# A change to a kernel

A Trainium2 kernel in Tile for eight cores. Each change is traced through the code before it is run; then its result is given, and at the end why.

## The inputs

From the reference program:

~~~python
D_MODEL = 1024
BATCH = 1
SEQ = 512
DEPTH = 2
N_A = DEPTH // 2
N_B = DEPTH - N_A
CONV_WIDTH = 31
N_HEADS = 8
HEAD_DIM = 64
V_DIM = 2 * HEAD_DIM
QK_WIDTH = 2 * N_HEADS * HEAD_DIM
V_WIDTH = N_HEADS * V_DIM
N_BUCKETS = 32
MAX_DISTANCE = 128
Q_BLOCK = 128
N_EXPERTS = 16
N_GROUPS = 4
EXPERTS_PER_GROUP = N_EXPERTS // N_GROUPS
TOP_K = 2
D_EXPERT = 512
ALPHA = (2.0 * DEPTH) ** 0.25
BETA = (8.0 * DEPTH) ** -0.25
LN_EPS = 1e-5
kernel_name = "yoco_conformer_diffattn_grouped_moe"
_drawn_inputs = setup_float32
def setup_float32(seed: int = 0) -> dict:
    key = jax.random.key(0)
    ks = jax.random.split(key, 32)
    nrm = jax.random.normal
    D, f32 = D_MODEL, jnp.float32
    w_kv_k = nrm(ks[9], (D, QK_WIDTH), f32) * D ** -0.5
    w_kv_v = nrm(ks[10], (D, V_WIDTH), f32) * D ** -0.5 * BETA
    return {
        "x": nrm(ks[0], (BATCH, SEQ, D), f32),
        "a_w_pw1": nrm(ks[1], (N_A, D, 2 * D), f32) * D ** -0.5,
        "a_b_pw1": 0.02 * nrm(ks[2], (N_A, 2 * D), f32),
        "a_w_dw": nrm(ks[3], (N_A, CONV_WIDTH, D), f32) * CONV_WIDTH ** -0.5,
        "a_b_dw": 0.02 * nrm(ks[4], (N_A, D), f32),
        "a_ln_g": 1.0 + 0.02 * nrm(ks[5], (N_A, D), f32),
        "a_ln_b": 0.02 * nrm(ks[6], (N_A, D), f32),
        "a_w_pw2": nrm(ks[7], (N_A, D, D), f32) * D ** -0.5 * BETA,
        "a_b_pw2": 0.02 * nrm(ks[8], (N_A, D), f32),
        "w_kv": jnp.concatenate([w_kv_k, w_kv_v], axis=1),
        "b_w_q": nrm(ks[11], (N_B, D, QK_WIDTH), f32) * D ** -0.5,
        "b_lambda": 0.1 * nrm(ks[12], (N_B, 4, HEAD_DIM), f32),
        "b_subln_g": 1.0 + 0.02 * nrm(ks[13], (N_B, V_DIM), f32),
        "b_w_o": nrm(ks[14], (N_B, V_WIDTH, D), f32) * V_WIDTH ** -0.5 * BETA,
        "rel_bias": 0.5 * nrm(ks[15], (N_BUCKETS, N_HEADS), f32),
        "ln_mix_g": 1.0 + 0.02 * nrm(ks[16], (DEPTH, D), f32),
        "ln_mix_b": 0.02 * nrm(ks[17], (DEPTH, D), f32),
        "ln_ffn_g": 1.0 + 0.02 * nrm(ks[18], (DEPTH, D), f32),
        "ln_ffn_b": 0.02 * nrm(ks[19], (DEPTH, D), f32),
        "router_w": nrm(ks[20], (D, N_EXPERTS), f32) * D ** -0.5,
        "router_bias": 0.01 * nrm(ks[21], (N_EXPERTS,), f32),
        "moe_w_gate": nrm(ks[22], (DEPTH, N_EXPERTS, D, D_EXPERT), f32) * D ** -0.5,
        "moe_w_up": nrm(ks[23], (DEPTH, N_EXPERTS, D, D_EXPERT), f32) * D ** -0.5,
        "moe_w_down": nrm(ks[24], (DEPTH, N_EXPERTS, D_EXPERT, D), f32) * D_EXPERT ** -0.5 * BETA,
    }
def setup_float32(seed=0):
    import zlib
    import numpy as np
    out = dict(_drawn_inputs(seed))
    spreads = {}
    factors = {'a_b_pw1': 3.638, 'b_subln_g': 4.482}
    for name, (base, spread) in spreads.items():
        noise = np.random.default_rng([zlib.crc32(name.encode()), seed]).standard_normal(out[name].shape)
        drawn = base * np.exp(spread * noise) if base else spread * noise
        out[name] = __import__('jax').numpy.asarray(drawn.astype(out[name].dtype))
    for name, factor in factors.items():
        out[name] = (out[name] * factor).astype(out[name].dtype)
    return out
def setup_inputs():
    return {k: jnp.asarray(v).astype(jnp.bfloat16) for k, v in setup_float32(0).items()}
~~~

## The kernel

This version passes the check below. Parts that the changes do not touch are left out, as marked.

~~~python
import math
import numpy as np
import ml_dtypes
from concourse import mybir
import concourse.bass as bass
BF = mybir.dt.bfloat16
F32 = mybir.dt.float32
I32 = mybir.dt.int32
ALU = mybir.AluOpType
ACTF = mybir.ActivationFunctionType
AX = mybir.AxisListType
ENG = mybir.EngineType
GROUPS = [list(range(8))]
EPS = 1e-5
ALPHA = 4.0 ** 0.25
LAM_INIT = 0.8 - 0.6 * math.exp(-0.3)
CW = 31
def input_shard_spec():
    c8 = ("core_a", "core_b", "hbm")
    return {
        "a_w_dw": (None, None, c8),
        "a_b_dw": (None, c8),
        "moe_w_gate": (None, c8, None, None),
        "moe_w_up": (None, c8, None, None),
        "moe_w_down": (None, c8, None, None),
    }
def _bucket(n):
    n = np.maximum(n, 0)
    nf = np.maximum(n, 1).astype(np.float32)
    large = 16 + (np.log(nf / np.float32(16)) / np.float32(math.log(8.0)) * np.float32(16)).astype(np.int32)
    large = np.minimum(large, 31)
    return np.where(n < 16, n, large)
def _consts():
    p = np.arange(128)
    ident = np.eye(128, dtype=np.float32)
    flip = ident[:, ::-1].copy()
    iota = np.tile(p[None, :], (128, 1)).astype(np.float32)
    tri = np.zeros((128, 128), np.float32)
    for t in range(128):
        for k in range(64):
            if k < t % 64:
                tri[k, t] = 1.0
            elif k == t % 64:
                tri[k, t] = -512.0
    oh = np.zeros((128, 384), np.float32)
    rel = 255 - np.arange(384)
    b = _bucket(rel)
    for j in range(384):
        if rel[j] >= 0:
            oh[b[j], j] += 1.0
            oh[31, j] -= 1.0
    id2 = (p[:, None] % 64 == np.arange(64)[None, :]).astype(np.float32)
    cb = np.concatenate([ident, id2, flip, iota, tri, oh], axis=1).astype(ml_dtypes.bfloat16)
    mp = (p[:, None] % 64 == p[None, :] % 64).astype(np.float32) / -1024.0
    j = np.arange(4)[None, :]
    e = np.arange(4)[:, None]
    ntie = np.where(j < e, -1e-30, np.where(j > e, 0.0, 1e-30)).astype(np.float32).reshape(1, 16)
    cf = np.concatenate([ident, mp, np.tile(ntie, (128, 1))], axis=1).astype(np.float32)
    return cb, cf
def kernel(tc, ins, outs):
    nc = tc.nc
    PE, DVE, ACT, POOL, SP = nc.tensor, nc.vector, nc.scalar, nc.gpsimd, nc.sync
    cb_np, cf_np = _consts()
    cb_d = nc.inline_tensor(cb_np, name="const_bf")
    cf_d = nc.inline_tensor(cf_np, name="const_f32")
    rv_d = nc.dram_tensor("rvec_scratch", [1, 384], BF)
    with tc.sbuf_pool(name="w", bufs=1) as wp, tc.sbuf_pool(name="a", bufs=1) as ap, \
            tc.sbuf_pool(name="t", bufs=2) as tp, tc.psum_pool(name="ps", bufs=7) as pp, tc.psum_pool(name="pj", bufs=1) as pj, \
            tc.manual_schedule(engines={ENG.PE, ENG.Activation, ENG.DVE, ENG.SP}):
        def bank(dt=F32):
            return pp.tile([128, 512 if dt == F32 else 1024], dt, tag="ps", name="ps")
        def coll(*parts, **kw):
            with tc.collective(replica_groups=GROUPS, shared_outs=[o for o, _ in parts], sems=len(parts)) as cc:
                incs = [cc.remote_dma_broadcast_einops(o, i, remote_sem=recv, **kw) for recv, (o, i) in zip(cc.sems, parts)]
                for recv, inc, (o, _) in zip(cc.sems, incs, parts):
                    cc.wait_inc(recv, inc, acquire=[o])
        def after(dma, ins):
            tc.add_manual_dep(dma.ins, ins.ins.name, mybir.DependencyInfo(mybir.DependencyClass.Sync, mybir.DependencyReason.DATA),
                              reason="bulk load stays behind the exchange")
        def rsqrt(out, v, n):
            va = tp.tile([128, n], F32, name="rq_a")
            vb = tp.tile([128, n], F32, name="rq_b")
            t = tp.tile([128, n], F32, name="rq_t")
            DVE.tensor_scalar(out.bitcast(I32), v.bitcast(I32), -0.5, float(0x5F1FFFF9), ALU.mult, ALU.add)
            DVE.tensor_scalar(va[:], v, -0.703952253, None, ALU.mult)
            DVE.tensor_scalar(vb[:], v, -0.5, None, ALU.mult)
            for w, c in ((va, 0.703952253 * 2.38924456), (vb, 1.5)):
                if n == 1:
                    DVE.scalar_tensor_tensor(t[:], out, w[:], out, ALU.mult, ALU.mult)
                else:
                    DVE.tensor_tensor(t[:], out, out, ALU.mult)
                    DVE.tensor_tensor(t[:], t[:], w[:], ALU.mult)
                DVE.scalar_tensor_tensor(out, t[:], c, out, ALU.add, ALU.mult)
        cb = wp.tile([128, 960], BF, name="cb")
        cf = wp.tile([128, 272], F32, name="cf")
        ident, id2 = cb[:, 0:128], cb[:, 128:192]
        flip, iota, tri = (cb[:, 192 + i * 128:320 + i * 128] for i in range(3))
        oh = cb[0:32, 576:960]
        identf = cf[:, 0:128]
        mpair = cf[:, 128:256]
        ntie = cf[:, 256:272]
        rows = wp.tile([64, 128], BF, name="rows")
        rows2 = wp.tile([48, 128], BF, name="rows2")
        junk = wp.tile([128, 512], BF, name="junk")
        wpa = wp.tile([128, 8, 128], BF, tag="wq", name="wpa")
        wpg = wp.tile([128, 8, 128], BF, tag="wk", name="wpg")
        xT = wp.tile([128, 8, 512], BF, tag="x8", name="xT")
        NR = 32 + 2 + 1
        for hf in range(2):
            SP.dma_start_transpose(out=xT[:, :, hf * 256:(hf + 1) * 256], in_=ins["x"][0, hf * 256:(hf + 1) * 256, :])
        pida = ACT.partition_id()
        w1 = ins["a_w_pw1"][0, :, :].rearrange("(k p) c -> p k c", p=128)
        DVE.memset(junk[:], 0.0)
        DVE.memset(rows[0:32, :], 0.0)
        ACT.dma_start(out=wpg[:], in_=w1[:, :, bass.ds(pida * 128 + 1024, 128)])
        POOL.dma_start(out=cb[:, 0:192], in_=cb_d[:, 0:192])
        POOL.dma_start(out=rows[0:31, :], in_=ins["a_w_dw"][0, :, :])
        POOL.dma_start(out=rows[34:35, :], in_=ins["a_b_dw"][:, :])
        ACT.dma_start(out=rows[32:34, :], in_=ins["a_b_pw1"][0, :].rearrange("(j c) -> j c", j=2)[:, bass.ds(pida * 128, 128)])
        ACT.dma_start(out=wpa[:], in_=w1[:, :, bass.ds(pida * 128, 128)])
        actw = wp.tile([128, 1], F32, name="actw")
        DVE.memset(actw[:], 0.0)
        ACT.activation(actw[:], actw[:], ACTF.Tanh)
        ACT.dma_start(out=cb[:, 192:960], in_=cb_d[:, 192:960])
        wp2 = wp.tile([128, 8, 1024], BF, tag="wbig", name="wp2")
        w2v = ins["a_w_pw2"][0, :, :].rearrange("(k p) c -> p k c", p=128)
        for q in range(2):
            SP.dma_start(out=wp2[:, q * 4:(q + 1) * 4, :], in_=w2v[:, q * 4:(q + 1) * 4, :])
        pid = SP.partition_id()
        for i, nm in enumerate(("ln_mix_g", "ln_mix_b")):
            SP.dma_start(out=rows2[i * 16:(i + 1) * 16, :], in_=ins[nm][:, :].rearrange("l (k p) -> (l k) p", k=8))
        for i, nm in enumerate(("a_ln_g", "a_ln_b")):
            SP.dma_start(out=rows2[32 + i * 8:40 + i * 8, :], in_=ins[nm][0, :].rearrange("(k p) -> k p", k=8))
        SP.dma_start(out=cf[:], in_=cf_d[:, :])
        xh = wp.tile([128, 512], BF, name="xh")
        for h in range(2):
            SP.dma_start(out=xh[h * 64:(h + 1) * 64, :], in_=ins["x"][0, bass.ds(pid * 64, 64), h * 512:(h + 1) * 512])
        def bvec(src, name, dep=None):
            t = wp.tile([128, 512], BF, name=name)
            for h in range(2):
                d = SP.dma_start(out=t[h * 64:(h + 1) * 64, :], in_=src[h * 512:(h + 1) * 512].unsqueeze(0).broadcast_to((64, 512)))
                if dep is not None:
                    after(d, dep)
            return t
        wrb = wp.tile([128, 8, 16], BF, name="wrb")
        SP.dma_start(out=wrb[:], in_=ins["router_w"][:, :].rearrange("(k p) e -> p k e", p=128))
        bp2 = bvec(ins["a_b_pw2"][0, :], "bp2")
        lnw = {}
        def lnvec(nm, l, dep=None):
            lnw[nm, l] = (bvec(ins[nm + "_g"][l, :], f"{nm}g{l}", dep), bvec(ins[nm + "_b"][l, :], f"{nm}b{l}", dep))
        rbb = wp.tile([64, 16], BF, name="rbb")
        relb = wp.tile([32, 1], BF, name="relb")
        lamt = wp.tile([128, 4, 64], BF, name="lamt")
        sgb = wp.tile([128, 128], BF, name="sgb")
        def early_loads(dep):
            lnvec("ln_mix", 0, dep)
            after(SP.dma_start(out=rbb[:], in_=ins["router_bias"][:].unsqueeze(0).broadcast_to((64, 16))), dep)
        def side_loads():
            SP.dma_start(out=relb[:], in_=ins["rel_bias"][:, bass.ds(pid, 1)])
            SP.dma_start(out=lamt[:].rearrange("p a b -> p (a b)"), in_=ins["b_lambda"][0, :, :].rearrange("a b -> (a b)").unsqueeze(0).broadcast_to((128, 256)))
            SP.dma_start(out=sgb[:], in_=ins["b_subln_g"][0, :].unsqueeze(0).broadcast_to((128, 128)))
        mw = {}
        def moe_load(l, e, which, dep=None, halves=(0, 1)):
            for nm in which:
                key = {"g": "moe_w_gate", "u": "moe_w_up", "d": "moe_w_down"}[nm]
                if (l, e, nm) not in mw:
                    mw[l, e, nm] = wp.tile([128, 4, 1024] if nm == "d" else [128, 8, 512], BF, tag=f"w{nm}{e}", name=f"w{nm}")
                t = mw[l, e, nm]
                for q in halves:
                    n = t.shape[1] // 2
                    d = SP.dma_start(out=t[:, q * n:(q + 1) * n, :],
                                     in_=ins[key][l, e, :, :].rearrange("(k p) c -> p k c", p=128)[:, q * n:(q + 1) * n, :])
                    if dep is not None:
                        after(d, dep)
        onesm = wp.tile([128, 128], BF, name="onesm")
        DVE.memset(onesm[:], 1.0 / 1024.0)
        ones1 = wp.tile([64, 128], BF, name="ones1")
        DVE.memset(ones1[:], 1.0)
        c8t = wp.tile([64, 128], BF, name="c8t")
        DVE.memset(c8t[:], 8.0)
        onesf = wp.tile([128, 64], F32, name="onesf")
        POOL.memset(onesf[:], 1.0)
        jps = pj.tile([128, 512], F32, name="jps")
        def warm(n):
            for _ in range(n):
                PE.matmul(jps[:], junk[:, 0:128], junk[:], start=True, stop=True)
        warm(11)
        cv = wp.tile([128, NR], F32, name="cv")
        hb = wp.tile([128, 33], F32, name="hb")
        dg = ap.tile([128, 2, 16, 64], BF, tag="Pm", name="dg")
# ... lines 191 to 205 left out
        G = [wp.tile([128, 32 + 512], BF, name=f"G{g}") for g in range(2)]
        for g in range(2):
            POOL.memset(G[g][:, 0:32], 0.0)
        def pw1(hf, w):
            p = bank()
            for k in range(8):
                PE.matmul(p[:, 0:256], w[:, k, :], xT[:, k, hf * 256:(hf + 1) * 256], start=k == 0, stop=k == 7)
            return p
        pgs_ = [pw1(0, wpg)]
        channel_vectors()
        pas_ = [pw1(0, wpa)]
        pgs_.append(pw1(1, wpg))
        pas_.append(pw1(1, wpa))
        for hf in range(2):
            pg, pa = pgs_[hf], pas_[hf]
            th = tp.tile([128, 256], F32, name="th")
            ACT.activation(th[:], pg[:, 0:256], ACTF.Tanh, bias=hb[:, 32:33], scale=0.5)
            aa = tp.tile([128, 256], F32, name="aa")
            ACT.activation(aa[:], pa[:, 0:256], ACTF.Identity, bias=ba)
            o = 32 + hf * 256
            lo, hi = slice(0, 64), slice(64, 128)
# ... lines 227 to 230 left out
        hc = ap.tile([128, 512], BF, name="hc")
# ... lines 232 to 240 left out
        wrf = wp.tile([128, 8, 16], F32, name="wrf")
# ... lines 242 to 244 left out
        gbc = wp.tile([128, 48], F32, name="gbc")
        DVE.tensor_copy(gbc[:], prw[:, 0:48])
        gw = wp.tile([128, 4, 8, 16], F32, name="gw")
        gws = wp.tile([128, 64], F32, name="gws")
        uc = wp.tile([64, 64], F32, name="uc")
        def router_gain():
            for i in range(4):
                POOL.tensor_tensor(gw[:, i], wrf[:], gbc[:, i * 8:(i + 1) * 8].unsqueeze(2).broadcast_to((128, 8, 16)), ALU.mult)
            DVE.tensor_reduce(gws[:].rearrange("p (i e) -> p i e", i=4), gw[:].rearrange("p i k e -> p i e k"), AX.X, ALU.add)
        def router_rows():
            puc = bank()
            PE.matmul(puc[0:64, 0:64], onesf[:], gws[:], start=True, stop=True)
            DVE.tensor_copy(uc[:], puc[0:64, 0:64])
        hr = ap.tile([128, 8, 64], BF, name="hr")
        with tc.issue_after(gcopy.ins):
            coll((hr[:], hc[:].rearrange("p (s f) -> p s f", s=8)), rearrange="R p S f -> S p R f")
        hsq = ap.tile([128, 8, 64], BF, name="hsq")
        hsq_i = DVE.tensor_tensor(hsq[:], hr[:], hr[:], ALU.mult)
# ... lines 263 to 273 left out
        msq = ap.tile([128, 64], F32, name="msq")
        ACT.activation(msq[:], pst[:, 0:64], ACTF.Square)
        mv = ap.tile([128, 64], F32, name="mvc")
        DVE.tensor_copy(mv[:], pst[:, 0:64])
        z = ap.tile([128, 8, 64], F32, tag="x3", name="z")
# ... lines 279 to 282 left out
        nv = ap.tile([128, 64], F32, name="nvc")
        DVE.scalar_tensor_tensor(nv[:], pst[:, 64:128], EPS, msq[:], ALU.add, ALU.subtract)
        rsd = ap.tile([128, 64], F32, name="rsd")
        rsqrt(rsd[:], nv[:], 64)
        zt = ap.tile([128, 8, 64], F32, tag="x2", name="zt")
        hn = ap.tile([128, 8, 64], BF, name="hn")
# ... lines 289 to 296 left out
        res1 = ap.tile([128, 512], F32, tag="res1", name="res1")
        DVE.scalar_tensor_tensor(res1[:], xh[:], ALPHA, bp2[:], ALU.mult, ALU.add)
        with tc.issue_after(zi.ins):
            router_gain()
        def proj_h(src, w):
            ps = bank()
            for k in range(8):
                for h in range(2):
                    PE.matmul(ps[h * 64:(h + 1) * 64, :], src[:, k, :], w[:, k, h * 512:(h + 1) * 512], start=k == 0, stop=k == 7)
            return [ps[:, 0:256], ps[:, 256:512]]
        def ln_h(pc, psc, resid, rsc, gb, name, router=None, heat=0):
            y = tp.tile([128, 512], F32, name="y")
            st = [tp.tile([128, 2], F32, name=f"st{i}") for i in range(2)]
            sq = tp.tile([128, 512], BF, name="sq")
            for c in range(2):
                cs = slice(c * 256, (c + 1) * 256)
                if rsc is None:
                    DVE.scalar_tensor_tensor(y[:, cs], pc[c], psc, resid[:, cs], ALU.mult, ALU.add, accum_out=st[0][:, c:c + 1])
                else:
                    DVE.scalar_tensor_tensor(y[:, cs], resid[:, cs], rsc, pc[c], ALU.mult, ALU.add, accum_out=st[0][:, c:c + 1])
                ACT.activation(sq[:, cs], y[:, cs], ACTF.Square, accum_out=st[1][:, c:c + 1])
            if router == 0:
                router_rows()
            if router is not None:
                ptr = bank()
                for j in range(4):
                    PE.transpose(ptr[:, j * 128:(j + 1) * 128], y[:, j * 128:(j + 1) * 128], identf)
                xtf = ap.tile([128, 4, 128], F32, tag="res1", name="xtf")
                ACT.copy(xtf[:].rearrange("p a b -> p (a b)"), ptr[:])
            p2 = bank()
            for c in range(2):
                for i in range(2):
                    PE.matmul(p2[:, i:i + 1], mpair, st[i][:, c:c + 1], start=c + i == 0, stop=c == 1, skip_group_check=True)
            t = tp.tile([128, 512], F32, name="lt")
            nm = tp.tile([128, 1], F32, name="lnm")
            ms = tp.tile([128, 1], F32, name="lms")
            var = tp.tile([128, 1], F32, name="var")
            rs = tp.tile([128, 1], F32, name="rs")
            DVE.tensor_copy(nm[:], p2[:, 0:1])
            DVE.tensor_scalar(ms[:], p2[:, 0:1], p2[:, 0:1], EPS, ALU.mult, ALU.subtract)
            DVE.scalar_tensor_tensor(var[:], p2[:, 1:2], -1.0, ms[:], ALU.mult, ALU.subtract)
            for c in range(2 if router is not None else 1):
                cs = slice(c * 256, (c + 1) * 256)
                ACT.activation(t[:, cs], y[:, cs], ACTF.Identity, bias=nm[:])
                POOL.tensor_tensor(t[:, cs], t[:, cs], gb[0][:, cs], ALU.mult)
            rsqrt(rs[:], var[:], 1)
            if router is None:
                DVE.scalar_tensor_tensor(t[:, 256:512], y[:, 256:512], nm[:], gb[0][:, 256:512], ALU.add, ALU.mult)
            if heat:
                warm(heat)
            nl = None
            if router is not None:
                pl = bank()
                for k in range(8):
                    h, j = divmod(k, 4)
                    PE.matmul(pl[0:64, 0:16], xtf[:, j, h * 64:(h + 1) * 64], gw[:, router, k, :], start=k == 0, stop=k == 7)
                warm(19)
                nl = tp.tile([64, 16], F32, name="nl")
                DVE.scalar_tensor_tensor(nl[:], uc[:, router * 16:(router + 1) * 16], nm[0:64, :], pl[0:64, 0:16], ALU.mult, ALU.add)
                DVE.scalar_tensor_tensor(nl[:], nl[:], rs[0:64, :], uc[:, (router + 2) * 16:(router + 3) * 16], ALU.mult, ALU.add)
            xb = ap.tile([128, 512], BF, tag="xb", name="xb")
            for c in range(2):
                DVE.scalar_tensor_tensor(xb[:, c * 256:(c + 1) * 256], t[:, c * 256:(c + 1) * 256], rs[:], gb[1][:, c * 256:(c + 1) * 256], ALU.mult, ALU.add)
            def fp32():
                x = ap.tile([128, 512], F32, tag=name, name=name)
                DVE.scalar_tensor_tensor(x[:], t[:], rs[:], gb[1][:], ALU.mult, ALU.add)
                return x
            return xb, fp32, nl
        def late_loads(dep):
            wqv = ins["b_w_q"][0, :, :].rearrange("(k p) c -> p k c", p=128)
            wkv = ins["w_kv"][:, :].rearrange("(k p) c -> p k c", p=128)
            L["wo"] = wp.tile([128, 8, 1024], BF, tag="wbig", name="wo")
            for n in ("wq", "wk", "wv"):
                L[n] = wp.tile([128, 8, 128], BF, tag=n, name=n)
            L["lnf0"] = lnvec("ln_ffn", 0)
            for s in range(2):
                after(SP.dma_start(out=L["wq"][:, :, s * 64:(s + 1) * 64], in_=wqv[:, :, bass.ds(pid * 64 + s * 512, 64)]), dep)
                after(SP.dma_start(out=L["wk"][:, :, s * 64:(s + 1) * 64], in_=wkv[:, :, bass.ds(pid * 64 + s * 512, 64)]), dep)
            after(SP.dma_start(out=L["wv"][:], in_=wkv[:, :, bass.ds(pid * 128 + 1024, 128)]), dep)
            for q in range(2):
                after(SP.dma_start(out=L["wo"][:, q * 4:(q + 1) * 4, :],
# ... lines 378 to 380 left out
        L = {}
        A = {}
        def attn_prep():
            prv = bank()
            PE.matmul(prv[0:1, 0:384], relb[:], oh, start=True, stop=True)
            rvec = wp.tile([1, 384], BF, name="rvec")
# ... lines 387 to 389 left out
            bt = [wp.tile([128, 128], BF, name=f"bt{i}") for i in range(2)]
# ... lines 391 to 393 left out
            sel2 = wp.tile([2, 2, 128], BF, name="sel2")
            for s in range(2):
                DVE.tensor_copy(sel2[:, s, :], ident[0:2, s:s + 1].broadcast_to((2, 128)))
            lp = wp.tile([128, 2, 64], F32, name="lp")
            l4 = lamt[:].rearrange("p (a b) f -> p a b f", b=2)
            DVE.tensor_tensor(lp[:], l4[:, :, 0, :], l4[:, :, 1, :], ALU.mult)
            ls = wp.tile([128, 2], F32, name="ls")
            DVE.tensor_reduce(ls[:], lp[:], AX.X, ALU.add)
            ACT.activation(ls[:], ls[:], ACTF.Exp)
            lam = wp.tile([128, 1], F32, name="lam")
            DVE.tensor_tensor(lam[:], ls[:, 0:1], ls[:, 1:2], ALU.subtract)
            DVE.tensor_scalar(lam[:], lam[:], LAM_INIT, None, ALU.add)
            sg = wp.tile([128, 128], F32, name="sg")
            DVE.tensor_scalar(sg[:], sgb[:], 1.0 - LAM_INIT, None, ALU.mult)
            A.update(bt=bt, sel2=sel2, lam=lam, sg=sg)
        def moe(xb, fp32, nl, l):
            xg = wp.tile([128, 8, 512], BF, tag="x8", name="xg")
            gsnd = ap.tile([64, 8, 2], F32, name=f"gsnd{l}")
            grcv = ap.tile([64, 8, 2], F32, name=f"grcv{l}")
            with tc.collective(replica_groups=GROUPS, shared_outs=[xg[:], grcv[:]], sems=2) as cc:
                xsem, gsem = cc.sems
                xinc = cc.remote_dma_broadcast_einops(xg[:], xb[:], remote_sem=xsem, repeat="R p f -> S p R f")
                ex = tp.tile([64, 16], F32, name="ex")
                ACT.activation(ex[:], nl[:], ACTF.Exp, scale=-1.0)
                DVE.tensor_scalar(ex[:], ex[:], 1.0, None, ALU.add)
                aff = tp.tile([64, 16], F32, name="aff")
                DVE.reciprocal(aff[:], ex[:])
                sel = tp.tile([64, 16], F32, name="sel")
                DVE.tensor_tensor(sel[:], aff[:], rbb[:], ALU.add)
                s4 = sel[:].rearrange("p (g e) -> p g e", g=4)
                dd = tp.tile([64, 4, 4, 4], F32, name="dd")
# ... lines 425 to 427 left out
                rank = tp.tile([64, 16], F32, name="rank")
                DVE.tensor_reduce(rank[:].rearrange("p (g e) -> p g e", g=4), dd[:], AX.X, ALU.add)
                s2 = tp.tile([64, 16], F32, name="s2")
                DVE.scalar_tensor_tensor(s2[:], rank[:], 1.5, sel[:], ALU.is_lt, ALU.mult)
                gsc = tp.tile([64, 4], F32, name="gsc")
                DVE.tensor_reduce(gsc[:], s2[:].rearrange("p (g e) -> p g e", g=4), AX.X, ALU.add)
                gd = tp.tile([64, 4, 4], F32, name="gd")
                DVE.tensor_tensor(gd[:], gsc[:].unsqueeze(1).broadcast_to((64, 4, 4)), gsc[:].unsqueeze(2).broadcast_to((64, 4, 4)), ALU.subtract)
                DVE.tensor_tensor(gd[:], gd[:], nt, ALU.is_gt)
                gr = tp.tile([64, 4], F32, name="gr")
                DVE.tensor_reduce(gr[:], gd[:], AX.X, ALU.add)
                afs = tp.tile([64, 16], F32, name="afs")
                DVE.scalar_tensor_tensor(afs[:], rank[:], 1.5, aff[:], ALU.is_lt, ALU.mult)
                g0 = tp.tile([64, 16], F32, name="g0")
                gs = tp.tile([64, 1], F32, name="gs")
# ... lines 443 to 445 left out
                DVE.tensor_scalar(gsnd[:].rearrange("p s e -> p (s e)"), g0[:], gs[:], None, ALU.mult)
                ginc = cc.remote_dma_broadcast_einops(grcv[:], gsnd[:], remote_sem=gsem, rearrange="R p S f -> S p R f")
                cc.wait_inc(gsem, ginc, acquire=[grcv[:]])
                cc.wait_inc(xsem, xinc, acquire=[xg[:]])
            x = fp32()
            mk = ap.tile([64, 8, 2], BF, tag="mk", name="mk")
# ... lines 452 to 464 left out
            pos = ap.tile([128, 16], F32, tag="pos", name="pos")
            DVE.tensor_copy(pos[:], ppos[:, 0:16])
            ghl = ap.tile([64, 8, 2, 2], BF, tag="ghl", name="ghl")
# ... lines 468 to 470 left out
            cm = ap.tile([128, 1], F32, tag="cm", name="cm")
            ci = ap.tile([1, 1], I32, name=f"ci{l}")
            dsn = [ap.tile([128, 8, 256], BF, tag=f"dsn{c}", name="dsn") for c in range(2)]
            def one_pass(q):
                pq = pos
                if q:
                    pq = tp.tile([128, 16], F32, name="posq")
                    DVE.tensor_scalar(pq[:], pos[:], -128.0 * q, None, ALU.add)
                Pm = ap.tile([128, 8, 2, 128], BF, tag="Pm", name="Pm")
# ... lines 480 to 491 left out
                xgt = ap.tile([128, 8, 256], BF, tag="xgt", name="xgt")
# ... lines 493 to 506 left out
                for e in range(2):
# ... lines 508 to 517 left out
                    t1 = tp.tile([128, 512], F32, name="t1")
                    ACT.activation(t1[:], pg[:], ACTF.Tanh, scale=0.5)
                    DVE.scalar_tensor_tensor(t1[:], t1[:], 1.0, pg[:], ALU.add, ALU.mult)
                    h_ = ap.tile([128, 4, 128], BF, tag=f"hm{e}", name=f"hm{e}")
                    DVE.tensor_tensor(h_[:].rearrange("p a b -> p (a b)"), t1[:], pu[:], ALU.mult)
                    hm.append(h_)
                if tail:
                    ht = tail_hidden(xt)
# ... lines 526 to 532 left out
                        PE.transpose(ppt[:, e * 512 + r * 64:e * 512 + (r + 1) * 64], Pm[0:64, r, e, :], ident[0:64, 0:64])
                gsl0 = tp.tile([128, 4], F32, name="gsl0")
                DVE.tensor_copy(gsl0[:], pgs[:, 0:4])
                gsl = ap.tile([128, 2], F32, tag="gsl", name="gsl")
                DVE.tensor_tensor(gsl[:], gsl0[:, 0:4:2], gsl0[:, 1:4:2], ALU.add)
                DVE.tensor_scalar(gsl[:], gsl[:], 0.5, None, ALU.mult)
                PT = ap.tile([128, 2, 8, 64], BF, tag="PT", name="PT")
                DVE.tensor_copy(PT[:].rearrange("p e r t -> p (e r t)"), ppt[:])
                if tail:
                    gst, PTt = tail_slots(Pt)
                ys = []
                for e in range(2):
                    wd = mw[l, e, "d"]
                    y_ = ap.tile([128, 1024], BF, tag=f"ym{e}", name=f"ym{e}")
                    py = [bank() for _ in range(2)]
                    for dt in range(4):
                        for h in range(2):
                            PE.matmul(py[h][:], hm[e][:, dt, :], wd[:, dt, h * 512:(h + 1) * 512], start=dt == 0, stop=dt == 3)
                    DVE.tensor_scalar(y_[:, 512:1024], py[1][:], gsl[:, e:e + 1], None, ALU.mult)
                    ACT.activation(y_[:, 0:512], py[0][:], ACTF.Copy, scale=gsl[:, e:e + 1])
                    ys.append(y_)
                    if tail and e == 0:
                        hT = tail_turn(ht)
                if tail:
                    yt = tail_down(hT, gst)
                parts = [(PT[:, e], ys[e]) for e in range(2)] + ([(PTt[:], yt)] if tail else [])
                def comb(pc, c, s2_, n):
                    P_, y_ = parts[n]
                    for s in range(2):
                        for h in range(2):
                            PE.matmul(pc[h * 64:(h + 1) * 64, s * 256:(s + 1) * 256], P_[:, s2_ * 2 + s, :],
                                      y_[:, h * 512 + c * 256:h * 512 + (c + 1) * 256], start=n == 0 and s == 0, stop=n == len(parts) - 1, skip_group_check=True)
                for c in range(2):
                    pcs = []
                    for s2_ in range(4):
                        pcs.append(bank())
                        if c == 0:
                            comb(pcs[s2_], c, s2_, 0)
                    for s2_ in range(4):
                        for n in range(1 - c, len(parts)):
                            comb(pcs[s2_], c, s2_, n)
                        dst = dsn[c][:, s2_ * 2:s2_ * 2 + 2, :].rearrange("p a b -> p (a b)")
                        if q:
                            DVE.tensor_tensor(dst, pcs[s2_][:], dst, ALU.add)
                        else:
                            (DVE.tensor_copy if s2_ % 2 else ACT.copy)(dst, pcs[s2_][:])
            def tail_onehot(base):
                pq = tp.tile([128, 16], F32, name="posq")
                DVE.tensor_scalar(pq[:], pos[:], -float(base), None, ALU.add)
                Pm = ap.tile([128, 8, 2, 64], BF, tag="Pm2", name="Pm2")
                for r in range(0, 8, 4):
                    DVE.tensor_tensor(Pm[:, r:r + 4].rearrange("p r e s -> p (r e) s"), iota[:, 0:64].unsqueeze(1).broadcast_to((128, 8, 64)),
                                      pq[:, 2 * r:2 * r + 8].unsqueeze(2).broadcast_to((128, 8, 64)), ALU.is_equal)
                return Pm
            def tail_gather(Pm):
                gb = [bank() for _ in range(2)]
                for r in range(8):
                    for j in range(4):
                        for h in range(2):
                            PE.matmul(gb[h][:, j * 128:(j + 1) * 128], xg[h * 64:(h + 1) * 64, r, j * 128:(j + 1) * 128],
                                      Pm[h * 64:(h + 1) * 64, r, :, :].rearrange("p e s -> p (e s)"),
                                      start=(r == 0 and j == 0), stop=r == 7, skip_group_check=True)
                xgt = ap.tile([128, 8, 128], BF, tag="xgt2", name="xgt2")
                for h in range(2):
                    dst = xgt[:, h * 4:(h + 1) * 4, :].rearrange("p a b -> p (a b)")
                    (DVE.tensor_copy if h else ACT.copy)(dst, gb[h][:])
                return xgt
            def tail_hidden(xgt):
                pg, pu = bank(), bank()
                for w, p in (("g", pg), ("u", pu)):
                    for k in range(8):
                        for e in range(2):
                            PE.matmul(p[e * 64:(e + 1) * 64, :], xgt[:, k, e * 64:(e + 1) * 64], mw[l, e, w][:, k, :], start=k == 0, stop=k == 7)
                t1 = tp.tile([128, 512], F32, name="t1")
                ACT.activation(t1[:], pg[:], ACTF.Tanh, scale=0.5)
                DVE.scalar_tensor_tensor(t1[:], t1[:], 1.0, pg[:], ALU.add, ALU.mult)
                hm = ap.tile([128, 512], BF, tag="hmt", name="hm2")
                DVE.tensor_tensor(hm[:], t1[:], pu[:], ALU.mult)
                return hm
            def tail_slots(Pm):
                pgs = bank()
                for r in range(8):
                    for e in range(2):
                        PE.matmul(pgs[e * 64:(e + 1) * 64, 0:2], Pm[0:64, r, e, :], ghl[:, r, e, :], start=r == 0, stop=r == 7)
                ppt = bank(BF)
                for r in range(8):
                    PE.transpose(ppt[:, r * 64:(r + 1) * 64], Pm[0:64, r, :, :].rearrange("p e s -> p (e s)"), ident[0:64, 0:64])
                gsl = ap.tile([128, 2], F32, tag="gsl2", name="gsl2")
                DVE.tensor_copy(gsl[:], pgs[:, 0:2])
                DVE.tensor_tensor(gsl[:, 0:1], gsl[:, 0:1], gsl[:, 1:2], ALU.add)
                DVE.tensor_scalar(gsl[:, 0:1], gsl[:, 0:1], 0.5, None, ALU.mult)
                PT = ap.tile([128, 8, 64], BF, tag="PT2", name="PT2")
                DVE.tensor_copy(PT[:].rearrange("p r t -> p (r t)"), ppt[:, 0:512])
                return gsl, PT
            def tail_turn(hm):
                pht = bank(BF)
                for dt in range(4):
                    PE.transpose(pht[:, dt * 128:(dt + 1) * 128], hm[:, dt * 128:(dt + 1) * 128], ident)
                hT = ap.tile([128, 4, 128], BF, tag="hT", name="hT")
                ACT.copy(hT[:].rearrange("p a b -> p (a b)"), pht[:, 0:512])
                return hT
            def tail_down(hT, gsl):
                y_ = ap.tile([128, 1024], BF, tag="ymt", name="y2")
                for h in range(2):
                    py = bank()
                    for dt in range(4):
                        for e in range(2):
                            PE.matmul(py[e * 64:(e + 1) * 64, :], hT[:, dt, e * 64:(e + 1) * 64], mw[l, e, "d"][:, dt, h * 512:(h + 1) * 512],
                                      start=dt == 0, stop=dt == 3)
                    if h:
                        DVE.tensor_scalar(y_[:, h * 512:(h + 1) * 512], py[:], gsl[:, 0:1], None, ALU.mult)
                    else:
                        ACT.activation(y_[:, h * 512:(h + 1) * 512], py[:], ACTF.Copy, scale=gsl[:, 0:1])
                return y_
            def tail_pass(base):
                Pm = tail_onehot(base)
                hm = tail_hidden(tail_gather(Pm))
                hT = tail_turn(hm)
                gsl, PT = tail_slots(Pm)
                y_ = tail_down(hT, gsl)
                for c in range(2):
                    for s2_ in range(4):
                        pc = bank()
                        dst = dsn[c][:, s2_ * 2:s2_ * 2 + 2, :].rearrange("p a b -> p (a b)")
                        PE.matmul(pc[:], ident, dst, start=True, stop=False, skip_group_check=True)
                        for s in range(2):
                            for h in range(2):
                                PE.matmul(pc[h * 64:(h + 1) * 64, s * 256:(s + 1) * 256], PT[:, s2_ * 2 + s, :],
                                          y_[:, h * 512 + c * 256:h * 512 + (c + 1) * 256], start=False, stop=True, skip_group_check=True)
                        (DVE.tensor_copy if s2_ % 2 else ACT.copy)(dst, pc[:])
            one_pass(0)
            rv = nc.values_load(ci[0:1, 0:1], engines=[ENG.PE, ENG.Activation, ENG.DVE], min_val=0, max_val=512,
                                skip_runtime_bounds_check_because="a count of 512 tokens")
            def beyond_192():
                with tc.If(rv > 192):
                    tail_pass(192)
                    with tc.If(rv > 256):
                        one_pass(2)
                        one_pass(3)
            if l == 1:
                beyond_192()
            else:
                with tc.If(rv > 128):
                    tail_pass(128)
                    beyond_192()
            rc = [ap.tile([128, 8, 256], BF, tag=f"rc{c}", name="rc") for c in range(2)]
            coll(*[(rc[c][:], dsn[c][:]) for c in range(2)], rearrange="R p S f -> S p R f")
            ps = [bank()[:, 0:256] for _ in range(2)]
            for c in range(2):
                for r in range(8):
                    sum_last = PE.matmul(ps[c], ident, rc[c][:, r, :], start=r == 0, stop=r == 7)
            return ps, x, sum_last
        pm0, x1, sum_last = moe(*ln_h(proj_h(hn, wp2), 0.5, res1, None, lnw["ln_mix", 0], "x1", router=0), 0)
        x2b, x2f, _ = ln_h(pm0, None, x1, ALPHA, lnw["ln_ffn", 0], "x2", heat=6)
        p2t = [bank(BF) for _ in range(2)]
        xa = []
        x2t = ap.tile([128, 2, 256], BF, name="x2t")
        for c in range(2):
            for j in range(2):
                PE.transpose(p2t[c][:, j * 128:(j + 1) * 128], x2b[:, c * 256 + j * 128:c * 256 + (j + 1) * 128], ident)
            (ACT.copy if c == 0 else DVE.tensor_copy)(x2t[:, c, :], p2t[c][:, 0:256])
            xa.append(wp.tile([128, 8, 2, 2, 64], BF, tag=f"xa{c}", name="xa"))
        warm(9)
        coll(*[(xa[c][:].rearrange("p r j h t -> p r (j h t)"), x2t[:, c, :]) for c in range(2)], repeat="R p f -> S p R f")
        x2 = x2f()
        pq, pk, pv = bank(), bank(), bank()
        def v_part(c, jj):
            for j, h in ((jj, 0), (jj, 1)):
                k = h * 4 + c * 2 + j
                for tt in range(4):
                    for th_ in range(2):
                        PE.matmul(pv[th_ * 64:(th_ + 1) * 64, tt * 128:(tt + 1) * 128], xa[c][:, 2 * tt + th_, j, h, :], L["wv"][:, k, :],
                                  start=c + j + h + tt == 0, stop=c * j * h == 1, skip_group_check=True)
        def qk_part(w, p, c):
            for j in range(2):
                for h in range(2):
                    m = PE.matmul(p[:], w[:, h * 4 + c * 2 + j, :], xa[c][:, :, j, h, :], start=c + j + h == 0, stop=c * j * h == 1)
            return m
        qk_part(L["wq"], pq, 0)
        qk_part(L["wk"], pk, 0)
        v_part(0, 0)
        kfirst = qk_part(L["wk"], pk, 1)
        qk_part(L["wq"], pq, 1)
        moe_load(1, 0, "gu", kfirst)
        moe_load(1, 1, "gu", kfirst)
        moe_load(1, 0, "d", kfirst)
        qT = ap.tile([128, 512], BF, name="qT")
        kT = ap.tile([128, 512], BF, name="kT")
        vv = ap.tile([128, 4, 130], BF, name="vv")
        POOL.memset(vv[:, :, 128:130], 1.0)
        DVE.tensor_copy(kT[:], pk[:])
        ACT.mul(qT[:, 256:512], pq[:, 256:512], 0.125)
        ACT.mul(qT[:, 0:256], pq[:, 0:256], 0.125)
        bt, sel2, lam, sg = A["bt"], A["sel2"], A["lam"], A["sg"]
        hd = [slice(0, 64), slice(64, 128)]
        blk = [slice(i * 128, (i + 1) * 128) for i in range(4)]
        nmx = ap.tile([128, 8], F32, name="nmx")
        o_ = ap.tile([128, 4, 128], F32, name="o_")
        ssq = ap.tile([128, 4], F32, name="ssq")
        def banks(*rows):
            bs, off, out = [bank() for _ in range(2)], 0, {}
            for i in rows:
                n = (i + 1) * 128
                out[i] = [b[:, off:off + n] for b in bs]
                off += n
            return bs, out, off
        def scores(*rows):
            _, o, _ = banks(*rows)
            for i in rows:
                for s in range(2):
                    PE.matmul(o[i][s], qT[hd[s], blk[i]], kT[hd[s], 0:(i + 1) * 128], start=i == rows[0], stop=False, skip_group_check=True)
            for i in rows:
                for s in range(2):
                    PE.matmul(o[i][s][:, blk[i]], flip, bt[0][:], start=False, stop=i == 0, skip_group_check=True)
                    if i:
                        PE.matmul(o[i][s][:, blk[i - 1]], flip, bt[1][:], start=False, stop=True, skip_group_check=True)
            for i in rows:
                for s in range(2):
                    DVE.tensor_reduce(nmx[:, 2 * i + s:2 * i + s + 1], o[i][s], AX.X, ALU.max, negate=True)
        def probs(*rows):
            bs, o, n = banks(*rows)
            for i in rows:
                for j in range(i + 1):
                    for s in range(2):
                        PE.matmul(o[i][s][:, blk[j]], kT[hd[s], blk[j]], qT[hd[s], blk[i]], start=j == 0 and i == rows[0], stop=False, skip_group_check=True)
            for i in rows:
                for s in range(2):
                    PE.matmul(o[i][s][:, blk[i]], bt[0][:], flip, start=False, stop=False, skip_group_check=True)
                    if i:
                        PE.matmul(o[i][s][:, blk[i - 1]], bt[1][:], flip, start=False, stop=False, skip_group_check=True)
            return bs, o, n
        def turn_max(i):
            PE.transpose(jps[0:2, blk[i]], nmx[:, 2 * i:2 * i + 2], identf)
        def copy_max(i):
            nmT = tp.tile([2, 128], BF, name=f"nmT{i}")
            ACT.copy(nmT[:], jps[0:2, blk[i]])
            return nmT
        def less_max(pr, nmT, s):
            _, o, _ = pr
            for i in o:
                PE.matmul(o[i][s], sel2[:, s, :], nmT[i][:].unsqueeze(1).broadcast_to((2, i + 1, 128)), start=False, stop=True, skip_group_check=True)
        def exps(pr, s):
            bs, o, n = pr
            e_ = tp.tile([128, 512], BF, name=f"e{s}")
            ACT.activation(e_[:, 0:n], bs[s][:, 0:n], ACTF.Exp)
            off = 0
            for i in o:
                et[i, s] = e_[:, off:off + (i + 1) * 128]
                off += (i + 1) * 128
        def attend(i):
            po = bank()
            for s in range(2):
                for j in range(i + 1):
                    PE.matmul(po[:, s * 256:s * 256 + 130], et[i, s][:, blk[j]], vv[:, j, :], start=j == 0, stop=j == i, skip_group_check=True)
            return po
        def combine(pos_):
            rr = {i: tp.tile([128, 2], F32, name=f"rr{i}") for i in pos_}
            t2 = {i: tp.tile([128, 128], F32, name=f"at{i % 2}") for i in pos_}
            for i, po in pos_.items():
                DVE.reciprocal(rr[i][:], po[:, 128:512:256])
            for i in pos_:
                DVE.tensor_tensor(rr[i][:, 1:2], rr[i][:, 1:2], lam[:], ALU.mult)
            for i, po in pos_.items():
                DVE.tensor_scalar(t2[i][:], po[:, 256:384], rr[i][:, 1:2], None, ALU.mult)
            for i, po in pos_.items():
                DVE.scalar_tensor_tensor(o_[:, i, :], po[:, 0:128], rr[i][:, 0:1], t2[i][:], ALU.mult, ALU.subtract)
        def squares(*rows):
            for i in rows:
                sq = tp.tile([128, 128], BF, name="osq")
                if i:
                    ACT.activation(sq[:], o_[:, i, :], ACTF.Square, accum_out=ssq[:, i:i + 1])
                else:
                    DVE.scalar_tensor_tensor(sq[:], o_[:, i, :], 1.0, o_[:, i, :], ALU.mult, ALU.mult, accum_out=ssq[:, i:i + 1])
        pf = bank(BF)
        ofT = ap.tile([128, 512], BF, name="ofT")
        def norm():
            vs = tp.tile([128, 4], F32, name="ovs")
            DVE.tensor_scalar(vs[:], ssq[:], 1.0 / 128.0, EPS, ALU.mult, ALU.add)
            rsv = tp.tile([128, 4], F32, name="orsv")
            rsqrt(rsv[:], vs[:], 4)
            for i in range(4):
                of = tp.tile([128, 128], BF, name=f"of{i % 2}")
                DVE.scalar_tensor_tensor(of[:], o_[:, i, :], rsv[:, i:i + 1], sg[:], ALU.mult, ALU.mult)
                PE.transpose(pf[:, blk[i]], of[:], ident)
                if i % 2:
                    cs = slice((i - 1) * 128, (i + 1) * 128)
                    ACT.copy(ofT[:, cs], pf[:, cs])
        et, nmT = {}, {}
        v_part(0, 1)
        scores(3)
        scores(2)
        v_part(1, 0)
        v_part(1, 1)
        turn_max(3)
        nmT[3] = copy_max(3)
        ACT.copy(vv[:, :, 0:128], pv[:].rearrange("p (a b) -> p a b", a=4))
        st3 = probs(3)
        less_max(st3, nmT, 0)
        less_max(st3, nmT, 1)
        scores(1, 0)
        turn_max(2)
        st2 = probs(2)
        exps(st3, 0)
        nmT[2] = copy_max(2)
        exps(st3, 1)
        less_max(st2, nmT, 0)
        less_max(st2, nmT, 1)
        st1 = probs(1, 0)
        exps(st2, 0)
        turn_max(1)
        turn_max(0)
        nmT[1] = copy_max(1)
        nmT[0] = copy_max(0)
        p3 = attend(3)
        exps(st2, 1)
        less_max(st1, nmT, 0)
        less_max(st1, nmT, 1)
        combine({3: p3})
        exps(st1, 0)
        p2_ = attend(2)
        exps(st1, 1)
        combine({2: p2_})
        squares(3, 2)
        combine({i: attend(i) for i in (1, 0)})
        squares(1, 0)
        warm(17)
        norm()
        warm(7)
        oT = ap.tile([128, 8, 64], BF, name="oT")
        coll((oT[:], ofT[:].rearrange("p (s f) -> p s f", s=8)), rearrange="R p S f -> S p R f")
        pm1, x3, _ = moe(*ln_h(proj_h(oT, L["wo"]), None, x2, ALPHA, lnw["ln_mix", 1], "x3", router=1), 1)
        x4, _, _ = ln_h(pm1, None, x3, ALPHA, lnw["ln_ffn", 1], "x4")
        xo = [ap.tile([128, 8, 256], BF, tag=f"rc{c}", name="xo") for c in range(2)]
        coll(*[(xo[c][:], x4[:, c * 256:(c + 1) * 256]) for c in range(2)], repeat="R p f -> S p R f")
        for c in range(2):
            for h in range(2):
                (ACT if h else SP).dma_start(out=outs[0][0, :, h * 512 + c * 256:h * 512 + (c + 1) * 256].rearrange("(r t) f -> t r f", r=8),
                             in_=xo[c][h * 64:(h + 1) * 64, :, :])
~~~

## The check

Each version is built for the chip and then run in the instruction-level simulator with its race detector on. The run must end, and the outputs must be finite and agree with the reference within bounds. A version can fail by a data race, a semaphore race, a deadlock, NaN or inf, wrong values, a read of memory that it has not written, or a refusal by the build. The simulator fills memory that was never written with NaN and refuses most reads of bytes that still belong to an earlier tile. Tile gives a tile its slot at its first write; tiles of one tag take their slots in the order in which the code first writes them, while other ready work may be reordered; a deadlock over slots is found when the kernel is built. The race detector takes semaphore waits and drains, with what follows from them, as order. Queue order serves between TensorE's matmuls and transposes, except in the row-tile case below; on another engine it does not order a compute instruction's write after an earlier compute instruction's read, whatever the distance. It also counts as data races, when nothing orders them, two engines on one PSUM bank and 32-partition quadrant, reads included; two matmuls from different row tiles of one tiling mode into one bank and quadrant; and two Pool instructions in which different Q7 cores both read or both write the same 16 partitions, the cores being counted from each operand's start partition. A wait on an engine's compute instruction covers its earlier compute instructions. Most reads of SBUF or PSUM bytes last written under another tensor's name are refused, padding included.

## Change 1, to the kernel above

~~~diff
--- before.py
+++ after.py
@@ -3,6 +3,7 @@
 import ml_dtypes
 from concourse import mybir
 import concourse.bass as bass
+from concourse.replica_groups import PhysicalAddress, get_dma_mask_from_physical, logical_to_physical_core_id
 BF = mybir.dt.bfloat16
 F32 = mybir.dt.float32
 I32 = mybir.dt.int32
@@ -863,7 +864,17 @@
         pm1, x3, _ = moe(*ln_h(proj_h(oT, L["wo"]), None, x2, ALPHA, lnw["ln_mix", 1], "x3", router=1), 1)
         x4, _, _ = ln_h(pm1, None, x3, ALPHA, lnw["ln_ffn", 1], "x4")
         xo = [ap.tile([128, 8, 256], BF, tag=f"rc{c}", name="xo") for c in range(2)]
-        coll(*[(xo[c][:], x4[:, c * 256:(c + 1) * 256]) for c in range(2)], repeat="R p f -> S p R f")
+        with tc.collective(replica_groups=GROUPS, shared_outs=[xo[0][:], xo[1][:]], sems=2) as cc:
+            for arm in tc.SwitchCoreId([ENG.Pool]):
+                r = arm.logical % 8
+                to = PhysicalAddress.from_phys(logical_to_physical_core_id(arm.logical - r, arm.node_id_4), node_id=arm.node_id_4)
+                mask = get_dma_mask_from_physical(arm.pa.phys, to.phys)
+                for c in range(2):
+                    cc.remote_dma(xo[c][:, r, :], x4[:, c * 256:(c + 1) * 256], remote_sem=cc.sems[c], pid=to.pnc, routing_id=to.rid, dma_engine_mask=mask)
+                if r == 0:
+                    n = sum(bin(get_dma_mask_from_physical(logical_to_physical_core_id(arm.logical + i, arm.node_id_4), to.phys)).count("1") for i in range(8))
+                    for c in range(2):
+                        cc.wait_inc(cc.sems[c], n, acquire=[xo[c][:]])
         for c in range(2):
             for h in range(2):
                 (ACT if h else SP).dma_start(out=outs[0][0, :, h * 512 + c * 256:h * 512 + (c + 1) * 256].rearrange("(r t) f -> t r f", r=8),
~~~

### Trace

1. The diff by hunks.
   - Hunk 1 imports `PhysicalAddress`, `get_dma_mask_from_physical` and `logical_to_physical_core_id`. No memory is touched.
   - Hunk 2 replaces the last `coll(...)`, a broadcast with `repeat="R p f -> S p R f"` into `xo[0]` and `xo[1]`, by a hand-written collective. It keeps `shared_outs=[xo[0][:], xo[1][:]]` and `sems=2`. A Pool switch over core ids issues two `cc.remote_dma` per arm into `xo[c][:, r, :]` on the core `to`. `cc.wait_inc` sits under `if r == 0`.
   - Tags `rc0` and `rc1` (bufs=1), the shape [128, 8, 256] BF and the final output DMAs stay as they were. No PSUM bank is involved.

2. Operands of the new DMA. `x4` is the first value of `ln_h`, namely `xb`, a BF tile [128, 512]. The slice `x4[:, c * 256:(c + 1) * 256]` is [128, 256], and `xo[c][:, r, :]` is [128, 256] BF. Row r starts at byte r * 512 of a 4096-byte row: r=0 gives 0..511, r=3 gives 1536..2047, r=7 gives 3584..4095. All are inside the tile, dim 0 is the partition dim, and the dtypes agree, so no cast arises. Both ends are SBUF. Shapes and memory close here.

3. Which core receives? In each arm `r = arm.logical % 8`, and `to` is built from `arm.logical - r`.
   - Arm 0: r=0, target 0, writing row 0 of core 0's `xo`.
   - Arm 4: r=4, target 4-4=0, writing row 4 of core 0's `xo`.
   - Arm 7: r=7, target 0, writing row 7 of core 0's `xo`.
   Over the eight cores, rows 0 to 7 of core 0's `xo[0]` and `xo[1]` are written, each once. No arm has core 1 to core 7 as its target. The removed broadcast had sent every core's slice to every core S.

4. Does core 0's wait cover all the data? The count is `n = sum(... for i in range(8))`, adding the set bits of the mask from each sender i to `to`. Each sender passes its own mask as `dma_engine_mask`. If a sender raises the semaphore once per engine in its mask, the sum is the complete count for one c. The sender's mask comes from `arm.pa.phys` and the receiver's from `logical_to_physical_core_id(arm.logical + i, ...)`; for i=r these name the same core. Semaphore c is used for column half c only, so the two halves do not fill each other's count. The Trainium skill's DMA page says that only the full count shows that all data landed, and the wait is for the full sum. The exact increment per engine in a remote DMA is not printed, so this rests on the helper; no contradiction appears on core 0.

5. Is core 0's slot safe when the remote rows land? `xo` has tag `rc{c}` with bufs=1, so it takes the slot of layer 1's `rc`. That `rc` is read by `PE.matmul(ps[c], ident, rc[c][:, r, :], ...)`, and those reads must end on core 0 before core 5, say, writes there. The new block still opens `tc.collective` with both tiles in `shared_outs`, the same declaration that the removed helper made for this slot pair. On the sender, `x4` depends on its own sums only, so the readiness of core 0 must come from the collective itself. The declaration carries it; the printed lines show nothing that removes it.

6. Engines next to the switch. It is on `[ENG.Pool]`, an engine that the kernel uses for memsets, elementwise work and collectives. The last Pool elementwise work is `POOL.tensor_tensor(t[:, cs], ...)` in `ln_h`, whose router-less call here covers c=0 only. `x4` is written by the two `DVE.scalar_tensor_tensor(xb[...])`, and the DMA's read of `x4` is a traced dependency on them. No Pool tile operand is added, so no clash of Q7 cores arises.

7. What do cores 1 to 7 do after the block? The final lines are unchanged and are under no core test: `for c in range(2): for h in range(2): (ACT if h else SP).dma_start(out=outs[0]..., in_=xo[c][h * 64:(h + 1) * 64, :, :])`. Every core issues four DMAs, reading all 8 rows of `xo[0]` and `xo[1]`. Who writes those bytes on core 3 under the name `xo`? By step 3 nobody: core 3's own `remote_dma` writes core 0, and no other core targets core 3. There is no local memset or copy into `xo` either.

8. What do the bytes hold there? On core 3 the slot's last writer is the layer 1 `moe` collective, `coll(*[(rc[c][:], dsn[c][:]) ...])`, which filled the tile named `rc`. `xo` is a new tile in the same slot. Its read on core 3 therefore meets bytes last written under another tensor's name, and the check refuses that. Could the `acquire` close it? `cc.wait_inc(cc.sems[c], n, acquire=[xo[c][:]])` is inside `if r == 0`, so cores 1 to 7 neither wait nor acquire, and an acquire would move no data in any case. Could `shared_outs` close it? It names the tiles to the collective; the bytes on core 3 remain those of `rc`. The suspicion stands.

9. Would another fault come earlier? A hang would need a wait without increments: the only waits on `cc.sems` are core 0's, and all eight cores send to it. Non-zero cores have no wait on these semaphores, so they go on to the output DMAs freely. A race on core 3 would need a concurrent writer of its `xo`, and none exists; the earlier `rc` arrivals were waited for before the summing matmuls. If the read were let through, cores 1 to 7 would store the expert partial sums instead of the final activations, which is a wrong value only after the refused read.

10. Weighing. Core 0's gather looks complete in rows, bytes and count. The certain fault is on the seven other cores: the unconditional output DMAs read `xo`, which nothing writes there, in slots still holding layer 1's `rc`. It holds on every schedule and comes at the first output DMA of such a core. What could spare the version is a tracker that takes the shared declaration as a write, which no printed line shows. The forecast is a refused read of another tile's data.

Verdict before the run: it reads memory that it has not written, or goes out of bounds (chance of passing: 10 in 100).

### Result

The version read memory that it had not written, or went out of bounds.

~~~text
concourse.bass_interp.WorkerFailure: Worker process crashed during simulation: 2 (exit code 1), 4 (exit code 1), 7 (exit code 1)
Worker 2 raised RuntimeError: Attempt to read data for sbuf tensor xo_4503 (id: 342) accessed memory that's potentially conflicting with
- rc_4440 (line 679, id: 327)
(The other workers' errors are in this exception's `raised`, and on stderr.)
~~~

## Why change 1 failed

Another version passed the same check. Against the failing version:

~~~diff
--- before.py
+++ after.py
@@ -676,6 +676,9 @@
                 with tc.If(rv > 128):
                     tail_pass(128)
                     beyond_192()
+            if l:
+                xo.append(wp.tile([128, 2, 8, 256], BF, tag="wbig", name="xo"))
+                DVE.memset(xo[0][:], 0.0)
             rc = [ap.tile([128, 8, 256], BF, tag=f"rc{c}", name="rc") for c in range(2)]
             coll(*[(rc[c][:], dsn[c][:]) for c in range(2)], rearrange="R p S f -> S p R f")
             ps = [bank()[:, 0:256] for _ in range(2)]
@@ -859,23 +862,23 @@
         warm(17)
         norm()
         warm(7)
+        xo = []
         oT = ap.tile([128, 8, 64], BF, name="oT")
         coll((oT[:], ofT[:].rearrange("p (s f) -> p s f", s=8)), rearrange="R p S f -> S p R f")
         pm1, x3, _ = moe(*ln_h(proj_h(oT, L["wo"]), None, x2, ALPHA, lnw["ln_mix", 1], "x3", router=1), 1)
         x4, _, _ = ln_h(pm1, None, x3, ALPHA, lnw["ln_ffn", 1], "x4")
-        xo = [ap.tile([128, 8, 256], BF, tag=f"rc{c}", name="xo") for c in range(2)]
-        with tc.collective(replica_groups=GROUPS, shared_outs=[xo[0][:], xo[1][:]], sems=2) as cc:
+        with tc.collective(replica_groups=GROUPS, shared_outs=[xo[0][:]], sems=2) as cc:
             for arm in tc.SwitchCoreId([ENG.Pool]):
                 r = arm.logical % 8
                 to = PhysicalAddress.from_phys(logical_to_physical_core_id(arm.logical - r, arm.node_id_4), node_id=arm.node_id_4)
                 mask = get_dma_mask_from_physical(arm.pa.phys, to.phys)
                 for c in range(2):
-                    cc.remote_dma(xo[c][:, r, :], x4[:, c * 256:(c + 1) * 256], remote_sem=cc.sems[c], pid=to.pnc, routing_id=to.rid, dma_engine_mask=mask)
+                    cc.remote_dma(xo[0][:, c, r, :], x4[:, c * 256:(c + 1) * 256], remote_sem=cc.sems[c], pid=to.pnc, routing_id=to.rid, dma_engine_mask=mask)
                 if r == 0:
                     n = sum(bin(get_dma_mask_from_physical(logical_to_physical_core_id(arm.logical + i, arm.node_id_4), to.phys)).count("1") for i in range(8))
                     for c in range(2):
-                        cc.wait_inc(cc.sems[c], n, acquire=[xo[c][:]])
+                        cc.wait_inc(cc.sems[c], n, acquire=[xo[0][:, c]])
         for c in range(2):
             for h in range(2):
                 (ACT if h else SP).dma_start(out=outs[0][0, :, h * 512 + c * 256:h * 512 + (c + 1) * 256].rearrange("(r t) f -> t r f", r=8),
-                             in_=xo[c][h * 64:(h + 1) * 64, :, :])
+                             in_=xo[0][h * 64:(h + 1) * 64, c])
~~~

In the changed collective every arm computes `arm.logical - r` as its target, so with eight cores all pushes land on the core whose `r` is 0. `cc.remote_dma(xo[c][:, r, :], ...)` therefore writes no byte of `xo` on the other seven. Yet the output DMAs, under no core test, read `xo[c][h * 64:(h + 1) * 64, :, :]` on every core. There the slot of tag `rc{c}` was last written under the name `rc`, by layer 1's exchange of `dsn`. Workers 2, 4 and 7 crashed; worker 2's message names exactly `xo` against `rc`. The deciding rule is the checker's: most reads of SBUF or PSUM bytes last written under another tensor's name are refused, these output DMAs' reads among them.

In the passing version `DVE.memset(xo[0][:], 0.0)` (hunk 1) writes the whole `xo` on every core, in a tile of tag `wbig`. Hunk 2 drops the tiles of tag `rc{c}`, redirects the pushes to `xo[0][:, c, r, :]`, and makes the outputs read that tile.

Seven cores still receive no activations: they store zeros. So the repair makes the read defined and leaves the gather on one core; that the check passes suggests only that core's output is compared. On a chip the failing code would store layer 1's partial sums from those cores; whether that harms depends on whether their outputs are used, which nothing printed settles.

The trace in hindsight. The forecast was right. Steps 3, 7 and 8 decided it: one target, unconditional reads, and a slot last written as `rc`; the message names that pair. Step 9's "the only waits on `cc.sems` are core 0's" is false, as is step 8's "cores 1 to 7 neither wait nor acquire": `wait_inc` only declares a count, and the output DMAs, which come after the switch, wait on every core for the largest count over the arms. On the seven other cores the join pads the semaphores up to that count, so nothing hangs, but no data arrives, and the forecast is unaffected. Step 4 rested on the helper for the increment per mask bit; the passing version keeps the same `n` expression and passes, so that doubt is settled for the simulator. Step 5 left the readiness of core 0's slot to the declaration; the passing version moved to another slot, so for the `rc` slot that stays unconfirmed. Step 9's second fault, wrong stores on seven cores, remains in the passing version as zeros. The other steps hold.

To carry over. When a broadcast to all cores becomes a gather to one, check on each non-receiving core who writes the destination tile, under that name, before any read that stays outside the core test.
